# A change to a kernel

A Trainium2 kernel in Tile for eight cores. Each change is traced through the code before it is run; then its result is given, and at the end why.

## The inputs

From the reference program:

~~~python
D_MODEL = 1024
BATCH = 1
SEQ = 2048
DEPTH = 2
CHUNK = 64
PLE_DIM = 256
N_A = DEPTH // 2
N_B = DEPTH - N_A
POOL_WINDOWS = (2, 4, 8, 16)
N_POOL_GROUPS = len(POOL_WINDOWS)
POOL_GROUP_DIM = D_MODEL // N_POOL_GROUPS
POOL_WMAX = max(POOL_WINDOWS)
SB_HEADS = 16
SB_HEAD_DIM = D_MODEL // SB_HEADS
SB_SCALE = SB_HEAD_DIM ** -0.5
Q_BLOCK = 128
EPS = 1e-6
kernel_name = "yoco_pool_stickbreaking_hybrid"
_drawn_inputs = setup_float32
def setup_float32(seed: int = 0) -> dict:
    key = jax.random.key(0)
    ks = jax.random.split(key, 20)
    D, C = D_MODEL, POOL_GROUP_DIM
    f32 = jnp.float32
    def nrm(k, shape, fan_in, gain=1.0):
        return jax.random.normal(k, shape, f32) * (gain * fan_in ** -0.5)
    def gain(k, shape):
        return 1.0 + 0.05 * jax.random.normal(k, shape, f32)
    return {
        "x": jax.random.normal(ks[0], (BATCH, SEQ, D), f32),
        "p": jax.random.normal(ks[1], (DEPTH, BATCH, SEQ, PLE_DIM), f32),
        "a_norm": gain(ks[2], (N_A, D)),
        "a_w_in": nrm(ks[3], (N_A, D, 2 * D), D),
        "a_w_group": nrm(ks[4], (N_A, N_POOL_GROUPS, C, C), C),
        "a_scale": gain(ks[5], (N_A, D)),
        "a_w_out": nrm(ks[6], (N_A, D, D), D, 0.5),
        "kv_norm": gain(ks[7], (D,)),
        "w_kv": nrm(ks[8], (D, 2 * D), D),
        "k_norm": gain(ks[9], (SB_HEAD_DIM,)),
        "b_norm": gain(ks[10], (N_B, D)),
        "b_w_in": nrm(ks[11], (N_B, D, 2 * D), D),
        "b_q_norm": gain(ks[12], (N_B, SB_HEAD_DIM)),
        "b_w_out": nrm(ks[13], (N_B, D, D), D, 0.5),
        "ple_w": nrm(ks[14], (DEPTH, PLE_DIM, D), PLE_DIM, 0.5),
        "ple_gate_w": nrm(ks[15], (DEPTH, D, D), D),
    }
def setup_float32(seed=0):
    import zlib
    import numpy as np
    out = dict(_drawn_inputs(seed))
    spreads = {}
    factors = {'a_norm': 3.169,
     'a_scale': 4.426,
     'kv_norm': 6.002,
     'k_norm': 8.0,
     'b_norm': 5.954,
     'b_q_norm': 8.0}
    for name, (base, spread) in spreads.items():
        noise = np.random.default_rng([zlib.crc32(name.encode()), seed]).standard_normal(out[name].shape)
        drawn = base * np.exp(spread * noise) if base else spread * noise
        out[name] = __import__('jax').numpy.asarray(drawn.astype(out[name].dtype))
    for name, factor in factors.items():
        out[name] = (out[name] * factor).astype(out[name].dtype)
    return out
def setup_inputs():
    return {k: jnp.asarray(v).astype(jnp.bfloat16) for k, v in setup_float32(0).items()}
~~~

## The kernel

This version passes the check below.

~~~python
import numpy as np
import ml_dtypes
import concourse.bass as bass
import concourse.tile as tile
from concourse import mybir
from contextlib import ExitStack
F32 = mybir.dt.float32
BF16 = mybir.dt.bfloat16
F16 = mybir.dt.float16
I32 = mybir.dt.int32
ACT = mybir.ActivationFunctionType
ALU = mybir.AluOpType
AX = mybir.AxisListType
PSUM = bass.MemoryType.PSUM
D = 1024
KT = 8
EPS = 1e-6
NC = 8
GROUPS = [list(range(8))]
WINDOWS = (2, 4, 8, 16)
def input_shard_spec() -> dict[str, tuple]:
    return {}
def _band_tables():
    t = np.arange(128)[None, :]
    s = np.arange(128)[:, None]
    k = np.arange(16)[:, None]
    th = np.arange(16)[None, :]
    def one(first):
        main = np.zeros((128, 4, 128), np.float32)
        halo = np.zeros((32, 4, 16), np.float32)
        out = np.zeros((128, 704), np.float32)
        for g, w in enumerate(WINDOWS):
            cnt = np.minimum(t + 1, w) if first else np.full_like(t, w)
            main[:, g] = np.where((s <= t) & (s > t - w), 1.0 / cnt, 0.0) - (s == t)
            if not first:
                halo[16:, g] = np.where(k - 16 > th - w, 1.0 / w, 0.0)
        out[:, 0:512] = main.reshape(128, 512)
        out[:, 512:640] = np.eye(128)
        out[:32, 640:704] = halo.reshape(32, 64)
        return out
    return np.concatenate([one(c == 0) for c in range(NC)], axis=0)
def _const_table():
    ident = np.eye(128, dtype=np.float32)
    flip = ident[::-1].copy()
    p = np.arange(128)[:, None]
    c = np.arange(128)[None, :]
    mask = np.where(c <= p, -1e30, 0.0)
    bf = np.concatenate([ident, mask], axis=1).astype(ml_dtypes.bfloat16).view(np.uint16)
    hf = np.concatenate([ident, flip], axis=1).astype(np.float16).view(np.uint16)
    return np.concatenate([bf, hf], axis=1).view(ml_dtypes.bfloat16)
def kernel(tc: tile.TileContext, ins: dict, outs: list) -> None:
    nc = tc.nc
    out = outs[0]
    bands_d = nc.inline_tensor(_band_tables().astype(np.float16), name="bands")
    const_d = nc.inline_tensor(_const_table(), name="consts")
    pid = nc.sync.partition_id()
    outer, stage_a = ExitStack(), ExitStack()
    def pool(es, name, bufs, **kw):
        return es.enter_context(tc.tile_pool(name=name, bufs=bufs, **kw))
    cp = pool(outer, "const", 1)
    kp = pool(outer, "keep", 1)
    sp = pool(outer, "small", 2)
    b1p = pool(outer, "b1", 2)
    bk = pool(outer, "b1keep", 1)
    psB = pool(outer, "psB", 2, space=PSUM)
    wa = pool(stage_a, "wA", 1)
    aa = pool(stage_a, "actA", 1)
    psA = pool(stage_a, "psA", 3, space=PSUM)
    consts = cp.tile([128, 512], BF16, name="consts_sb")
    nc.scalar.dma_start(out=consts[:], in_=const_d[:, :])
    ident, mask = consts[:, 0:128], consts[:, 128:256]
    ident16, flip16 = consts[:, 256:384].bitcast(F16), consts[:, 384:512].bitcast(F16)
    band_sb = [cp.tile([128, 704], F16, name=f"band{h}") for h in range(2)]
    grow = cp.tile([32, 128], BF16, name="grow")
    hrow = cp.tile([2, 128], BF16, name="hrow")
    for n, src in enumerate([ins["a_norm"][0, :], ins["a_scale"][0, :], ins["b_norm"][0, :], ins["kv_norm"][:]]):
        nc.scalar.dma_start(out=grow[8 * n:8 * n + 8, :], in_=src.rearrange("(kt p) -> kt p", p=128))
    x_sb = [aa.tile([128, D], BF16, name=f"x{h}") for h in range(2)]
    xh_sb = [aa.tile([128, D], BF16, name=f"xo{h}", tag=f"sg{h}") for h in range(2)]
    warm = cp.tile([128, 1], F32, name="warm")
    nc.vector.memset(warm[:], 0.0)
    nc.scalar.activation(warm[:], warm[:], ACT.Sigmoid)
    for h in range(2):
        for q in range(1, 4):
            nc.gpsimd.memset(xh_sb[h][32 * q:32 * q + 32, :], 0.0)
    def load_x(h):
        nc.sync.dma_start(out=x_sb[h][:], in_=ins["x"][0, bass.ds(pid * 128 + 1024 * h, 128), :])
        prev = (pid + 15) % 16
        lo = prev * 128 + 96 if h == 0 else pid * 128 + 992
        nc.sync.dma_start(out=xh_sb[h][0:32, :], in_=ins["x"][0, bass.ds(lo, 32), :])
    def load_w(p_, src, cols, name, splits=1, after=None):
        w = p_.tile([128, src.shape[0] // 128, cols], BF16, tag=name, name=name)
        v = src.rearrange("(kt p) n -> p kt n", p=128)
        step = cols // splits
        for s in range(splits):
            ld = nc.sync.dma_start(out=w[:, :, s * step:(s + 1) * step], in_=v[:, :, s * step:(s + 1) * step])
            if after is not None:
                tc.add_manual_dep(ld.ins, after.ins.name,
                                  mybir.DependencyInfo(mybir.DependencyClass.Sync, mybir.DependencyReason.DATA),
                                  reason="load behind the exchange")
        return w
    load_x(0)
    nc.sync.dma_start(out=band_sb[0][:], in_=bands_d[bass.ds(pid * 128, 128), :])
    w_in = wa.tile([128, KT, 2048], BF16, name="w_in")
    w_in_v = ins["a_w_in"][0].rearrange("(kt p) n -> p kt n", p=128)
    for s in range(4):
        nc.sync.dma_start(out=w_in[:, :, s * 512:(s + 1) * 512], in_=w_in_v[:, :, s * 512:(s + 1) * 512])
        if s == 0:
            load_x(1)
            nc.sync.dma_start(out=band_sb[1][:], in_=bands_d[128:256, :])
    w_grp = wa.tile([128, 4, 2, 256], BF16, name="w_grp")
    nc.sync.dma_start(out=w_grp[:], in_=ins["a_w_group"][0].rearrange("g (ct p) d -> p g ct d", p=128))
    w_out = load_w(wa, ins["a_w_out"][0], D, "w_out", 2)
    p_sb = []
    for h in range(2):
        pt = aa.tile([128, 256], BF16, name=f"p0{h}")
        nc.sync.dma_start(out=pt[:], in_=ins["p"][0, 0, bass.ds(pid * 128 + 1024 * h, 128), :])
        p_sb.append(pt)
    for n, src in enumerate([ins["k_norm"].rearrange("(o h p) -> o h p", o=1, h=1),
                             ins["b_q_norm"].rearrange("o (h p) -> o h p", h=1)]):
        nc.sync.dma_start(out=hrow[n:n + 1, :].rearrange("o (h p) -> o h p", h=2), in_=src.to_broadcast([1, 2, 64]))
    ple0 = load_w(wa, ins["ple_w"][0], D, "ple0")
    gate0 = load_w(wa, ins["ple_gate_w"][0], D, "gate0", 2)
    w4r = bk.tile([128, KT, 512], BF16, name="w4r", tag="kv")
    w4 = kp.tile([128, KT, 512], F16, name="w4")
    for n, (src, off) in enumerate([
        (ins["b_w_in"][0], 0), (ins["w_kv"], 0), (ins["w_kv"], 1024), (ins["b_w_in"][0], 1024),
    ]):
        v = src.rearrange("(kt p) n -> p kt n", p=128)
        nc.sync.dma_start(out=w4r[:, :, n * 128:(n + 1) * 128], in_=v[:, :, bass.ds(pid * 128 + off, 128)])
    ple1 = load_w(kp, ins["ple_w"][1], D, "ple1")
    p1_sb = []
    for h in range(2):
        pt = kp.tile([128, 256], BF16, name=f"p1{h}")
        nc.sync.dma_start(out=pt[:], in_=ins["p"][1, 0, bass.ds(pid * 128 + 1024 * h, 128), :])
        p1_sb.append(pt)
    zeros = cp.tile([128, 1], F32, name="zeros")
    nc.gpsimd.memset(zeros[:], 0.0)
    gps0 = psA.tile([128, 1024], BF16, tag="d0", name="gT")
    nc.tensor.transpose(gps0[:, 0:32], grow[:], ident[0:32, 0:32])
    gains = cp.tile([128, 32], F32, name="gains")
    nc.vector.tensor_copy(gains[:], gps0[:, 0:32])
    a_norm, a_scale = gains[:, 0:8], gains[:, 8:16]
    def rsqrt(ss, n, inv, tag):
        v = sp.tile([128, n], F32, name="rs_v", tag=f"{tag}v")
        nc.vector.tensor_scalar(v[:], ss, inv, EPS, op0=ALU.mult, op1=ALU.add)
        y = sp.tile([128, n], I32, name="rs_y", tag=f"{tag}y")
        nc.vector.tensor_scalar(y[:], v[:].bitcast(I32), -0.5, float(0x5F3759DF), op0=ALU.mult, op1=ALU.add)
        yf = y[:].bitcast(F32)
        t = sp.tile([128, n], F32, name="rs_t", tag=f"{tag}t")
        for _ in range(2):
            nc.vector.scalar_tensor_tensor(t[:], yf, -0.5, v[:], op0=ALU.mult, op1=ALU.mult)
            nc.vector.tensor_tensor(t[:], t[:], yf, op=ALU.mult)
            nc.vector.scalar_tensor_tensor(yf, t[:], 1.5, yf, op0=ALU.add, op1=ALU.mult)
        return yf
    def transposes(src, perm, dst_ps, n=KT):
        for kt in range(n):
            nc.tensor.transpose(dst_ps[:, kt * 128:(kt + 1) * 128], src[:, kt * 128:(kt + 1) * 128], perm)
    class Stream:
        def __init__(self, act, ps, sfx):
            self.act, self.ps, self.sfx = act, ps, sfx
            self.n = 0
        def sb(self, shape, dtype, tag, name=None):
            self.n += 1
            return self.act.tile(shape, dtype, tag=f"{tag}{self.sfx}", name=f"{name or tag}{self.sfx}_{self.n}")
        def d(self, dtype=F32):
            self.n += 1
            return self.ps.tile([128, 512 if dtype == F32 else 1024], dtype, tag=f"d{self.sfx}",
                                name=f"d{self.sfx}_{self.n}")
    def gate_stage(S, xa, pt, ple, gate, res, ev=None, add=None):
        xab = S.sb([128, D], BF16, "xab")
        nc.scalar.copy(xab[:], xa[:])
        tps = S.d(BF16)
        transposes(xab, ident, tps)
        xaT = S.sb([128, KT, 128], BF16, "pooT")
        if ev is None:
            nc.vector.tensor_copy(xaT[:].rearrange("p a b -> p (a b)"), tps[:])
        else:
            nc.scalar.copy(xaT[:].rearrange("p a b -> p (a b)"), tps[:])
        pps = S.d(BF16)
        transposes(pt, ident, pps, 2)
        pT = S.sb([128, 2, 128], BF16, "pT")
        nc.scalar.copy(pT[:].rearrange("p a b -> p (a b)"), pps[:, 0:256])
        for n in range(2):
            sl = slice(n * 512, (n + 1) * 512)
            gps = S.d()
            for kt in range(KT):
                nc.tensor.matmul(gps[:], lhsT=xaT[:, kt, :], rhs=gate[:, kt, sl], start=kt == 0, stop=kt == KT - 1)
            sg = S.sb([128, 512], F32, "sg")
            nc.scalar.activation(sg[:], gps[:], ACT.Sigmoid)
            lps = S.d()
            for kt in range(2):
                nc.tensor.matmul(lps[:], lhsT=pT[:, kt, :], rhs=ple[:, kt, sl], start=kt == 0, stop=kt == 1)
            nc.vector.tensor_tensor(sg[:], lps[:], sg[:], op=ALU.mult)
            (add or nc.vector).tensor_tensor(res[:, sl], xa[:, sl], sg[:], op=ALU.add)
    def phase_a(h, S):
        stat = cp.tile([128, 2], F32, name=f"statA{h}")
        nc.vector.memset(stat[:], 1.0)
        junk = S.sb([128, D], BF16, "xab")
        junk2 = S.sb([128, D], BF16, "hn")
        nc.vector.tensor_tensor_reduce(junk[:], x_sb[h][:], x_sb[h][:], 1.0, 0.0, ALU.mult, ALU.add, stat[:, 0:1])
        nc.scalar.activation(junk2[0:32, :], xh_sb[h][0:32, :], ACT.Square, accum_out=stat[0:32, 1:2])
        rA = rsqrt(stat[:], 2, 1.0 / D, f"rA{h}")
        bs = S.sb([128, 704], F16, "xs")
        nc.vector.tensor_scalar(bs[:, 0:640], band_sb[h][:, 0:640], rA[:, 0:1], None, op0=ALU.mult)
        nc.vector.tensor_scalar(bs[:, 640:704], band_sb[h][:, 640:704], rA[:, 1:2], None, op0=ALU.mult)
        hpT = S.sb([128, KT, 512], F16, "hpT")
        for kt in range(KT):
            ps = S.d()
            nc.tensor.matmul(ps[:], lhsT=x_sb[h][:, kt * 128:(kt + 1) * 128], rhs=bs[:, 0:512],
                             start=True, stop=False, skip_group_check=True)
            nc.tensor.matmul(ps[:].rearrange("p (g t) -> p g t", g=4)[:, :, 0:16],
                             lhsT=xh_sb[h][:, kt * 128:(kt + 1) * 128],
                             rhs=bs[:, 640:704].rearrange("p (g t) -> p g t", g=4),
                             start=False, stop=True, skip_group_check=True)
            if kt % 2:
                nc.scalar.activation(hpT[:, kt, :], ps[:], ACT.Copy, scale=a_norm[:, kt:kt + 1])
            else:
                nc.vector.tensor_scalar(hpT[:, kt, :], ps[:], a_norm[:, kt:kt + 1], None, op0=ALU.mult)
        hT = S.sb([128, KT, 128], F16, "hT")
        for q in range(2):
            tps = S.d()
            for kt in range(4 * q, 4 * q + 4):
                nc.tensor.matmul(tps[:, (kt % 4) * 128:(kt % 4) * 128 + 128], lhsT=x_sb[h][:, kt * 128:(kt + 1) * 128],
                                 rhs=bs[:, 512:640], start=True, stop=True)
            nc.vector.tensor_tensor(hT[:, 4 * q:4 * q + 4, :], tps[:].rearrange("p (a b) -> p a b", a=4),
                                    a_norm[:, 4 * q:4 * q + 4].unsqueeze(2).to_broadcast([128, 4, 128]), op=ALU.mult)
        pooT = S.sb([128, KT, 128], F16, "pooT")
        for half in range(2):
            ps = S.d()
            for c in range(4):
                ct = half * 4 + c
                for kt in range(KT):
                    nc.tensor.matmul(ps[:, c * 128:(c + 1) * 128], lhsT=w_in[:, kt, ct * 128:(ct + 1) * 128],
                                     rhs=hpT[:, kt, (ct // 2) * 128:(ct // 2 + 1) * 128],
                                     start=kt == 0, stop=kt == KT - 1)
            nc.scalar.copy(pooT[:, half * 4:half * 4 + 4, :].rearrange("p a b -> p (a b)"), ps[:])
        zs = S.sb([128, KT, 128], F16, "zs")
        for half in range(2):
            ps = S.d()
            for c in range(4):
                ct = half * 4 + c
                for kt in range(KT):
                    nc.tensor.matmul(ps[:, c * 128:(c + 1) * 128],
                                     lhsT=w_in[:, kt, 1024 + ct * 128:1024 + (ct + 1) * 128],
                                     rhs=hT[:, kt, :], start=kt == 0, stop=kt == KT - 1)
            zsl = zs[:, half * 4:half * 4 + 4, :]
            nc.scalar.activation(zsl.rearrange("p a b -> p (a b)"), ps[:], ACT.Sigmoid)
            for c in range(4):
                ct = half * 4 + c
                nc.vector.scalar_tensor_tensor(zs[:, ct, :], ps[:, c * 128:(c + 1) * 128],
                                               a_scale[:, ct:ct + 1], zs[:, ct, :], op0=ALU.mult, op1=ALU.mult)
        yT = S.sb([128, KT, 128], F16, "hT")
        for half in range(2):
            ps = S.d()
            for c in range(4):
                dt_ = half * 4 + c
                g, dd = dt_ // 2, dt_ % 2
                for ct in range(2):
                    nc.tensor.matmul(ps[:, c * 128:(c + 1) * 128], lhsT=w_grp[:, g, ct, dd * 128:(dd + 1) * 128],
                                     rhs=pooT[:, 2 * g + ct, :], start=ct == 0, stop=ct == 1)
            nc.vector.tensor_tensor(yT[:, half * 4:half * 4 + 4, :].rearrange("p a b -> p (a b)"), ps[:],
                                    zs[:, half * 4:half * 4 + 4, :].rearrange("p a b -> p (a b)"), op=ALU.mult)
        xa = S.sb([128, D], F32, "xa")
        for n in range(2):
            ps = S.d()
            for kt in range(KT):
                nc.tensor.matmul(ps[:], lhsT=yT[:, kt, :], rhs=w_out[:, kt, n * 512:(n + 1) * 512],
                                 start=kt == 0, stop=kt == KT - 1)
            nc.vector.tensor_tensor(xa[:, n * 512:(n + 1) * 512], ps[:], x_sb[h][:, n * 512:(n + 1) * 512], op=ALU.add)
        x1 = kp.tile([128, D], F32, name=f"x1{h}")
        gate_stage(S, xa, p_sb[h], ple0, gate0, x1)
        return x1
    def phase_a_tail(h, S, x1):
        st = sp.tile([128, 1], F32, name=f"st{h}", tag=f"st{h}")
        junk = S.sb([128, D], BF16, "xab")
        nc.scalar.activation(junk[:], x1[:], ACT.Square, accum_out=st[:])
        r1 = rsqrt(st[:], 1, 1.0 / D, f"r1{h}")
        xn = S.sb([128, D], F16, "hn")
        nc.vector.tensor_scalar(xn[:], x1[:], r1[:, 0:1], None, op0=ALU.mult)
        tps = S.d(F16)
        transposes(xn, flip16, tps)
        xs = kp.tile([128, D], F16, name=f"xs{h}")
        nc.scalar.copy(xs[:], tps[:])
        return xs
    def exchange(dst, src, pattern, kind):
        with tc.collective(replica_groups=GROUPS, shared_outs=[dst], sems=1) as cc:
            (recv,) = cc.sems
            inc = cc.remote_dma_broadcast_einops(dst, src, remote_sem=recv, **{kind: pattern})
            cc.wait_inc(recv, inc, acquire=[dst], expected_ns=6500)
    for n in range(4):
        for kt in range(KT):
            gi = 16 if n in (0, 3) else 24
            nc.gpsimd.tensor_scalar(w4[:, kt, n * 128:(n + 1) * 128], w4r[:, kt, n * 128:(n + 1) * 128],
                                    gains[:, gi + kt:gi + kt + 1], 1.0, op0=ALU.mult, op1=ALU.mult)
    kv = bk.tile([128, 2, 16, 128], F16, name="kv", tag="kv")
    kT, vv = kv[:, 0], kv[:, 1]
    qp = bk.tile([128, 16, 2, 128], F16, name="qp")
    zz = bk.tile([128, 16, 128], F16, name="zz")
    qkn = [bk.tile([128, 2, 3, 128], F16, name=f"qkn{n}") for n in range(2)]
    for n in range(2):
        nc.gpsimd.memset(qkn[n][:], 0.0)
    xall = [kp.tile([128, 8, D], F16, name="xall0", tag="xall0"), None]
    x1s = [None, None]
    def rsqrt_ops(ss, n, inv, tag):
        v = sp.tile([128, n], F32, name="rs_v", tag=f"{tag}v")
        y = sp.tile([128, n], I32, name="rs_y", tag=f"{tag}y")
        t = sp.tile([128, n], F32, name="rs_t", tag=f"{tag}t")
        yf = y[:].bitcast(F32)
        ops = [
            lambda: nc.vector.tensor_scalar(v[:], ss, inv, EPS, op0=ALU.mult, op1=ALU.add),
            lambda: nc.vector.tensor_scalar(y[:], v[:].bitcast(I32), -0.5, float(0x5F3759DF), op0=ALU.mult, op1=ALU.add),
        ]
        for _ in range(2):
            ops += [
                lambda: nc.vector.scalar_tensor_tensor(t[:], yf, -0.5, v[:], op0=ALU.mult, op1=ALU.mult),
                lambda: nc.vector.tensor_tensor(t[:], t[:], yf, op=ALU.mult),
                lambda: nc.vector.scalar_tensor_tensor(yf, t[:], 1.5, yf, op0=ALU.add, op1=ALU.mult),
            ]
        return ops, yf
    class B1:
        def __init__(self, g):
            self.g = g
            self.raw = b1p.tile([128, 2, 256], F32, name=f"raw{g}", tag="raw")
            self.sq = b1p.tile([128, 2, 256], F32, name=f"sq{g}", tag="sq")
            self.ps, self.sgz = [None, None], [None, None]
        def mm(self, a, part):
            i = 2 * self.g + a
            if part == 0:
                self.ps[a] = psB.tile([128, 512], F32, tag="d", name=f"b{self.g}{a}")
            for kt in range(4 * part, 4 * part + 4):
                self.last = nc.tensor.matmul(self.ps[a][:], lhsT=xall[i // 8][:, i % 8, kt * 128:(kt + 1) * 128],
                                             rhs=w4[:, kt, :], start=kt == 0, stop=kt == KT - 1)
        def evac(self, a):
            ps, i = self.ps[a], 2 * self.g + a
            nc.scalar.copy(self.raw[:, a, :], ps[:, 0:256])
            nc.scalar.activation(self.sq[:, a, :], ps[:, 0:256], ACT.Square)
            nc.scalar.copy(vv[:, 15 - i, :], ps[:, 256:384])
            self.sgz[a] = b1p.tile([128, 128], F32, name=f"sgz{i}", tag="sgz")
            nc.scalar.activation(self.sgz[a][:], ps[:, 384:512], ACT.Sigmoid)
        def silu(self, a):
            nc.vector.tensor_tensor(zz[:, 15 - 2 * self.g - a, :], self.ps[a][:, 384:512], self.sgz[a][:], op=ALU.mult)
        def chain(self):
            ssum = sp.tile([128, 8], F32, name=f"ssum{self.g}", tag="ssum")
            ops, rr = rsqrt_ops(ssum[:], 8, 1.0 / 64, "rq")
            self.rr = rr.rearrange("p (a g) -> p a g", a=2)
            return [lambda: nc.vector.tensor_reduce(ssum[:], self.sq[:].rearrange("p a (g d) -> p (a g) d", d=64),
                                                    axis=AX.X, op=ALU.add)] + ops
        def norm(self, eng):
            qk = qkn[self.g % 2]
            for a in range(2):
                flat = qk[:, a].rearrange("p b c -> p (b c)")
                eng.tensor_tensor(
                    flat.rearrange("p (g d) -> p g d", d=64)[:, 0:4:3, :],
                    self.raw[:, a, 0:128].rearrange("p (g d) -> p g d", d=64),
                    self.rr[:, a, 0:2].unsqueeze(2).to_broadcast([128, 2, 64]), op=ALU.mult)
                eng.tensor_tensor(
                    qk[:, a, 2, :].rearrange("p (g d) -> p g d", d=64),
                    self.raw[:, a, 128:256].rearrange("p (g d) -> p g d", d=64),
                    self.rr[:, a, 2:4].unsqueeze(2).to_broadcast([128, 2, 64]), op=ALU.mult)
        def transpose(self):
            self.tps = psB.tile([128, 1024], F16, tag="d", name=f"bt{self.g}")
            for a in range(2):
                for w in range(3):
                    nc.tensor.transpose(self.tps[:, (a * 4 + w) * 128:(a * 4 + w + 1) * 128],
                                        qkn[self.g % 2][:, a, w, :], ident16)
        def place(self):
            t4 = self.tps[:].rearrange("p (a w t) -> p a w t", a=2, w=4)
            for a in range(2):
                slot = 15 - 2 * self.g - a
                nc.scalar.copy(qp[:, slot], t4[:, a, 0:2, :])
                self.placed = nc.scalar.activation(kT[:, slot, :], t4[:, a, 2, :], ACT.Copy, scale=gqk[:])
        def project_now(self):
            for a in range(2):
                self.mm(a, 0)
                self.mm(a, 1)
                self.evac(a)
                self.silu(a)
            for op in self.chain():
                op()
            self.norm(nc.vector)
    S0, S1 = Stream(aa, psA, "0"), Stream(aa, psA, "1")
    x1s[0] = phase_a(0, S0)
    xs0 = phase_a_tail(0, S0, x1s[0])
    hps = psB.tile([128, 1024], BF16, tag="d", name="hT_")
    nc.tensor.transpose(hps[:, 0:2], hrow[:], ident[0:2, 0:2])
    hg = cp.tile([128, 2], F32, name="hg")
    nc.vector.tensor_copy(hg[:], hps[:, 0:2])
    gqk = cp.tile([128, 1], F32, name="gqk")
    nc.vector.tensor_tensor(gqk[:], hg[:, 0:1], hg[:, 1:2], op=ALU.mult)
    exchange(xall[0][:], xs0[:], "R p f -> S p R f", "repeat")
    x1s[1] = phase_a(1, S1)
    b1s = [B1(0)]
    b1s[0].project_now()
    with tc.issue_after(b1s[0].last.ins):
        xs1 = phase_a_tail(1, S1, x1s[1])
    stage_a.close()
    rt = dict(reuse_waits="tile")
    bp = pool(outer, "B", 1, **rt)
    pP = pool(outer, "attP", 4, **rt)
    pa = pool(outer, "att", 4, **rt)
    fp = pool(outer, "fin", 1, **rt)
    psT = pool(outer, "psT", 2, space=PSUM, **rt)
    psO = pool(outer, "psO", 1, space=PSUM, **rt)
    psL = pool(outer, "psL", 3, space=PSUM, **rt)
    xall[1] = bp.tile([128, 8, D], F16, name="xall1", tag="xall1")
    exchange(xall[1][:], xs1[:], "R p f -> S p R f", "repeat")
    ysends = [bp.tile([128, 8, 128], F16, name=f"ys{h}") for h in range(2)]
    yrecvs = [bp.tile([128, 8, 128], F16, name=f"yr{h}") for h in range(2)]
    def final(h):
        S = Stream(fp, psB, "")
        xb = S.sb([128, D], F32, "xa")
        for n in range(2):
            ps = S.d()
            for kt in range(KT):
                nc.tensor.matmul(ps[:], lhsT=yrecvs[h][:, kt, :], rhs=b_out[:, kt, n * 512:(n + 1) * 512],
                                 start=kt == 0, stop=kt == KT - 1)
            nc.vector.tensor_tensor(xb[:, n * 512:(n + 1) * 512], ps[:], x1s[h][:, n * 512:(n + 1) * 512], op=ALU.add)
        res = S.sb([128, D], BF16, f"res{h}")
        gate_stage(S, xb, p1_sb[h], ple1, gate1, res, *((nc.scalar, nc.gpsimd) if h == 0 else ()))
        every = (kp, bp)[h].tile([128, 8, D], BF16, name=f"every{h}", tag=f"xall{h}")
        exchange(every[:], res[:], "R p f -> S p R f", "repeat")
        nc.sync.dma_start(out=out[0, h * 1024:(h + 1) * 1024, :].rearrange("(r p) f -> p r f", p=128), in_=every[:])
    def split(n, most):
        k = -(-n // most)
        return [n // k + (1 if x < n % k else 0) for x in range(k)]
    class Tile16:
        def __init__(self, i):
            self.i, self.slot, self.nblk = i, 15 - i, i + 1
            self.P, self.ops, self.first = [None, None], None, None
            self.a, self.aT, self.tps = {}, {}, {}
        def logits(self, hd, b0, nb):
            if b0 == 0:
                self.P[hd] = pP.tile([128, 2049], F32, name=f"P{self.i}{hd}", tag="P")
                nc.gpsimd.memset(self.P[hd][:, 0:1], 1.0)
            w, sl = nb * 128, self.slot + b0
            l = psL.tile([128, 512], F32, tag="l", name="l")
            nc.tensor.matmul(l[:, 0:w], lhsT=qp[:, self.slot, hd, :],
                             rhs=kT[:, sl:sl + nb, :].rearrange("p a b -> p (a b)"),
                             start=True, stop=b0 > 0, skip_group_check=True)
            if b0 == 0:
                nc.tensor.matmul(l[:, 0:128], lhsT=ident, rhs=mask, start=False, stop=True, skip_group_check=True)
            nc.scalar.activation(l[:, 0:w], l[:, 0:w], ACT.Sigmoid, scale=-0.125)
            return l
        def scan(self, hd, b0, nb, l):
            w, p0, P = nb * 128, b0 * 128, self.P[hd]
            nc.vector.tensor_tensor_scan(P[:, p0 + 1:p0 + w + 1], l[:, 0:w], zeros[:].to_broadcast([128, w]),
                                         1.0 if b0 == 0 else P[:, p0:p0 + 1], op0=ALU.mult, op1=ALU.add)
        def sub(self, hd, done, n):
            W, c0, P = n * 128, done * 128, self.P[hd]
            a = pa.tile([128, 1024], F16, name=f"a{self.i}{hd}{done}", tag="a")
            nc.gpsimd.tensor_tensor(a[:, 0:W], P[:, c0:c0 + W], P[:, c0 + 1:c0 + W + 1], op=ALU.subtract)
            self.a[hd, done] = a
        def flip(self, hd, done, n):
            tps = psT.tile([128, 1024], F16, tag="t", name="t")
            a = self.a[hd, done]
            for b in range(n):
                nc.tensor.transpose(tps[:, b * 128:(b + 1) * 128], a[:, b * 128:(b + 1) * 128], ident16)
            aT = pa.tile([128, 1024], F16, name=f"aT{self.i}{hd}{done}", tag="aT")
            nc.scalar.copy(aT[:, 0:n * 128], tps[:, 0:n * 128])
            self.aT[hd, done] = aT
        def pv(self, hd, done, n):
            if self.ops is None:
                self.ops = psO.tile([128, 128], F32, tag="o", name=f"o{self.i}")
            aT = self.aT[hd, done]
            for b in range(n):
                mm = nc.tensor.matmul(self.ops[:, hd * 64:hd * 64 + 64], lhsT=aT[:, b * 128:(b + 1) * 128],
                                      rhs=vv[:, self.slot + done + b, hd * 64:hd * 64 + 64],
                                      start=self.first is None, stop=done + b == self.nblk - 1, skip_group_check=True)
                if self.first is None:
                    self.first = mm
                elif done + b == 0:
                    tc.add_manual_dep(mm.ins, self.first.ins.name,
                                      mybir.DependencyInfo(mybir.DependencyClass.NoSync, mybir.DependencyReason.DATA),
                                      reason="the first matmul clears the bank's written bits")
        def gate(self):
            self.yrow = pa.tile([128, 128], F16, name=f"yrow{self.i}", tag="yrow")
            nc.vector.tensor_tensor(self.yrow[:], self.ops[:], zz[:, self.slot, :], op=ALU.mult)
        def turn(self):
            self.ty = psT.tile([128, 1024], F16, tag="t", name="ty")
            nc.tensor.transpose(self.ty[:, 0:128], self.yrow[:], flip16)
        def send(self):
            nc.vector.tensor_copy(ysends[self.i // 8][:, self.i % 8, :], self.ty[:, 0:128])
    pieces, start_of = [], {}
    for i in range(16):
        start_of[i] = len(pieces)
        tile_i, done = Tile16(i), 0
        for n in split(i + 1, 8):
            b0 = done
            parts = split(n, 4)
            for x, nb in enumerate(parts):
                for hd in range(2):
                    pieces.append((tile_i, hd, b0, nb, (done, n) if x == len(parts) - 1 else None))
                b0 += nb
            done += n
    N = len(pieces)
    at = {}
    def later(k, fn, *args):
        at.setdefault(k, []).append((fn, args))
    def place_b1(g, steps, chain0, per, t_step):
        box = []
        def quarter(x):
            if x == 0:
                box.append(B1(g))
                b1s.append(box[0])
            box[0].mm(x // 2, x % 2)
        for x, k in enumerate(steps):
            later(k, quarter, x)
            if x % 2:
                later(k + 1, lambda a: box[0].evac(a), x // 2)
                later(k + 2, lambda a: box[0].silu(a), x // 2)
        ops = []
        later(chain0, lambda: ops.extend(box[0].chain()))
        k = chain0
        for x in range(9):
            later(k, lambda x: ops[x](), x)
            if x % per == per - 1:
                k += 1
        later(k + 1, lambda: box[0].norm(nc.gpsimd))
        later(t_step, lambda: box[0].transpose())
        later(t_step + 1, lambda: box[0].place())
    for g in range(1, 3):
        b1s.append(B1(g))
        b1s[g].project_now()
        b1s[g - 1].transpose()
        b1s[g - 1].place()
    b_out = load_w(bp, ins["b_w_out"][0], D, "b_out", after=b1s[1].placed)
    gate1 = load_w(bp, ins["ple_gate_w"][1], D, "gate1", after=b1s[1].placed)
    later(3, lambda: b1s[2].transpose())
    later(4, lambda: b1s[2].place())
    place_b1(3, [0, 1, 2, 4], 6, 3, 12)
    place_b1(4, [5, 6, 7, 8], 11, 2, 20)
    place_b1(5, [10, 12, 14, 16], 19, 1, 32)
    place_b1(6, [20, 22, 24, 26], 29, 1, 42)
    place_b1(7, [30, 33, 36, 39], 42, 1, 56)
    later(start_of[8] + 9, lambda: exchange(yrecvs[0][:], ysends[0][:], "R p S f -> S p R f", "rearrange"))
    with tc.manual_schedule(engines={mybir.EngineType.PE, mybir.EngineType.Activation, mybir.EngineType.DVE,
                                     mybir.EngineType.Pool}):
        ls = {}
        for k in range(-2, N + 12):
            if k + 2 < N:
                t, hd, b0, nb, _ = pieces[k + 2]
                ls[k + 2] = t.logits(hd, b0, nb)
            if 0 <= k < N:
                t, hd, b0, nb, end = pieces[k]
                t.scan(hd, b0, nb, ls.pop(k))
                if end is not None:
                    t.sub(hd, *end)
                    later(k + 3 + hd, t.flip, hd, *end)
                    later(k + 4 + hd, t.pv, hd, *end)
                    if hd == 1 and sum(end) == t.nblk:
                        later(k + 6, t.gate)
                        later(k + 7, t.turn)
                        later(k + 8, t.send)
            for fn, args in at.pop(k, []):
                fn(*args)
        assert not at, at
    final(0)
    exchange(yrecvs[1][:], ysends[1][:], "R p S f -> S p R f", "rearrange")
    final(1)
    outer.close()
~~~

## The check

Each version is built for the chip and then run in the instruction-level simulator with its race detector on. The run must end, and the outputs must be finite and agree with the reference within bounds. A version can fail by a data race, a semaphore race, a deadlock, NaN or inf, wrong values, a read of memory that it has not written, or a refusal by the build. The simulator fills memory that was never written with NaN and refuses most reads of bytes that still belong to an earlier tile. Tile gives a tile its slot at its first write; tiles of one tag take their slots in the order in which the code first writes them, while other ready work may be reordered; a deadlock over slots is found when the kernel is built.

## Change 1, to the kernel above

~~~diff
--- before.py
+++ after.py
@@ -398,7 +398,7 @@
     rt = dict(reuse_waits="tile")
     bp = pool(outer, "B", 1, **rt)
     pP = pool(outer, "attP", 4, **rt)
-    pa = pool(outer, "att", 4, **rt)
+    pa = pool(outer, "att", 5, **rt)
     fp = pool(outer, "fin", 1, **rt)
     psT = pool(outer, "psT", 2, space=PSUM, **rt)
     psO = pool(outer, "psO", 1, space=PSUM, **rt)
@@ -480,7 +480,7 @@
             self.ty = psT.tile([128, 1024], F16, tag="t", name="ty")
             nc.tensor.transpose(self.ty[:, 0:128], self.yrow[:], flip16)
         def send(self):
-            nc.vector.tensor_copy(ysends[self.i // 8][:, self.i % 8, :], self.ty[:, 0:128])
+            nc.scalar.copy(ysends[self.i // 8][:, self.i % 8, :], self.ty[:, 0:128])
     pieces, start_of = [], {}
     for i in range(16):
         start_of[i] = len(pieces)
@@ -516,23 +516,23 @@
             later(k, lambda x: ops[x](), x)
             if x % per == per - 1:
                 k += 1
-        later(k + 1, lambda: box[0].norm(nc.gpsimd))
+        later(k + (per < 9), lambda: box[0].norm(nc.gpsimd if g > 2 else nc.vector))
         later(t_step, lambda: box[0].transpose())
         later(t_step + 1, lambda: box[0].place())
-    for g in range(1, 3):
-        b1s.append(B1(g))
-        b1s[g].project_now()
-        b1s[g - 1].transpose()
-        b1s[g - 1].place()
-    b_out = load_w(bp, ins["b_w_out"][0], D, "b_out", after=b1s[1].placed)
-    gate1 = load_w(bp, ins["ple_gate_w"][1], D, "gate1", after=b1s[1].placed)
-    later(3, lambda: b1s[2].transpose())
-    later(4, lambda: b1s[2].place())
-    place_b1(3, [0, 1, 2, 4], 6, 3, 12)
-    place_b1(4, [5, 6, 7, 8], 11, 2, 20)
-    place_b1(5, [10, 12, 14, 16], 19, 1, 32)
+    b1s.append(B1(1))
+    b1s[1].project_now()
+    b1s[0].transpose()
+    b1s[0].place()
+    b_out = load_w(bp, ins["b_w_out"][0], D, "b_out", after=b1s[0].placed)
+    gate1 = load_w(bp, ins["ple_gate_w"][1], D, "gate1", after=b1s[0].placed)
+    later(0, lambda: b1s[1].transpose())
+    later(0, lambda: b1s[1].place())
+    place_b1(2, [-2, -1, 0, 1], 3, 9, 4)
+    place_b1(3, [2, 3, 4, 5], 7, 3, 12)
+    place_b1(4, [6, 7, 8, 9], 12, 2, 19)
+    place_b1(5, [11, 13, 15, 17], 20, 1, 32)
     place_b1(6, [20, 22, 24, 26], 29, 1, 42)
-    place_b1(7, [30, 33, 36, 39], 42, 1, 56)
+    place_b1(7, [29, 32, 35, 38], 41, 1, 56)
     later(start_of[8] + 9, lambda: exchange(yrecvs[0][:], ysends[0][:], "R p S f -> S p R f", "rearrange"))
     with tc.manual_schedule(engines={mybir.EngineType.PE, mybir.EngineType.Activation, mybir.EngineType.DVE,
                                      mybir.EngineType.Pool}):
@@ -546,12 +546,13 @@
                 t.scan(hd, b0, nb, ls.pop(k))
                 if end is not None:
                     t.sub(hd, *end)
-                    later(k + 3 + hd, t.flip, hd, *end)
-                    later(k + 4 + hd, t.pv, hd, *end)
+                    later(k + (3 if t.i > 3 else 4) + hd, t.flip, hd, *end)
+                    later(k + (4 if t.i > 3 else 6) + hd, t.pv, hd, *end)
                     if hd == 1 and sum(end) == t.nblk:
-                        later(k + 6, t.gate)
-                        later(k + 7, t.turn)
-                        later(k + 8, t.send)
+                        e = k if t.i > 3 else k + 2
+                        later(e + 6, t.gate)
+                        later(e + 7, t.turn)
+                        later(e + 8, t.send)
             for fn, args in at.pop(k, []):
                 fn(*args)
         assert not at, at
~~~

### Trace

**1. The hunks.**
- `pa` bufs 4 to 5: tags `a`, `aT`, `yrow`.
- `send`: the PSUM-to-SBUF copy of `ty` moves from DVE to ACT.
- `place_b1`: `norm` at `k + (per < 9)`, on DVE for g=2.
- Group 2 moves from `project_now` into the steps. Group 1's transpose and place move to step 0, the `b_out`/`gate1` loads hang on `b1s[0].placed`, and groups 3 to 5 and 7 get new steps. This touches psB tag `d` (2 banks), `raw`, `sq`, `sgz`, `qkn`.
- Tiles 0 to 3: flip one step later, pv and gate/turn/send two later. This touches psO (1 bank) and psT (2 banks).

**2. Space.** The 5 KiB margin is close, so bytes per partition.
- const about 4672; keep 8192+4096+1024+8192+4096+16384 = 41984; small 18 tags × 64 = 1152; b1 9216; b1keep 23552. Sum 80576.
- B 57344; attP 4 × 8224 = 32896; att 5 × 4352 = 21760; fin 14848. Sum 126848.
- Total 207424 against about 208 KiB. Stage A is larger: 80576 + 73728 + 58112 = 212416. It fits. PSUM stays 2+2+1+3 = 8 banks.

**3. Is every block placed before its logits?** Pieces per tile: 2 for tiles 0–3, 4 for tiles 4–7, 6 for tile 8, 8 for each of 9–15. Starts: tile 2 at 4, tile 4 at 8, tile 6 at 16, tile 8 at 24, tile 10 at 38, tile 12 at 54, tile 14 at 70; N = 86. `t.logits` runs two steps early.
- Place steps: g1 0, g2 5, g3 13, g4 20, g5 33, g6 43, g7 57.
- First needs: 2, 6, 14, 22, 36, 52, 68. All are met, and `vv` and `zz` of each group are written before place.

**4. Group 2 inside one step.** Quarters run at -2, -1, 0, 1; evac at 0 and 2; silu at 1 and 3. `at[3]` holds silu a1, then the chain, then nine ops, since `per` 9 advances k only after x=8. So `norm` lands at 4+0. `at[4]` holds norm first and transpose second, by order of `later` calls. The loop begins at -2, so those keys are popped. `b1s[1]` exists before the loop and `g` is a parameter, so each lambda sees its own group. `norm(nc.vector)` takes SBUF operands, all starting at partition 0.

**5. psB tag `d`, two banks.** Are there more than two live tiles?
- Step -2: b20 takes a bank after group 1's and bt0's reads.
- Step 0: bt1 takes the other; `place` of g1 on ACT frees it, then b21 is written in the same step. That place follows only sigmoid 2, whose logits precede b21 on PE.
- Step 2: b30 takes b20's bank (silu at 1). Step 4: bt2 takes b21's (silu at 3).
- Step 4 also first-writes b31 while b30 is live until silu at step 5 and bt2 until place at step 5.

Does that stop? PE stands at b31. ACT's place of g2 follows sigmoid 7, whose logits follow b31 on PE, so bt2's bank cannot come first. The other bank can: silu a0 of g3 on DVE needs evac a0, which on ACT follows only sigmoid 6, issued before b31. DVE ahead of it has scans 4 and 5 (logits of steps 2 and 3) and norm g2. None needs b31, so b30 frees and PE continues.

**6. psB from there on.** b40 at 6 uses bt2's bank; b41 at 8 uses b31's (silu 7); b50 at 11 uses b40's (silu 9); bt3 at 12 uses b41's (silu 11); b51 at 15 uses bt3's (place 13); bt4 at 19 uses b50's (silu 15); b60 at 20 follows silu 19; b61 at 24 uses bt4's. b70 at 29, bt5 at 32, b71 at 35, bt6 at 42 and bt7 at 56 all find a free bank.

**7. Reuse of `raw`, `sq`, `qkn`.** raw4 is written at 8 after norm g2 at 4; raw5 at 14 after norm g3 at 11; raw6 at 23 after 17; raw7 at 33 after norm g5 at 30. `qkn` for norms g3, g4, g5, g6, g7 at 11, 17, 30, 39, 51 follows transposes at 0, 4, 12, 19, 32. In order throughout.

**8. psO, one bank.** For tile i ≤ 3, pv runs at 2i+6 and 2i+8, gate at 2i+9. Tile i+1's first pv is at 2i+8, so it waits on PE for a gate one step later.
- Tile 1 at step 8 waits for gate 0 at 9. DVE before that gate: scan 9, g3's ops and silu g4 a0, whose evac is early in step 8 and reads b40, finished at 7. No dependence on the stopped pv.
- Tile 1's gate at 11: silu g4 a1 needs evac at 10, ahead of step 10's aT copies on ACT.
- Boundary 3 to 4: tile 4 has pieces 8–11, pv at 14 and 16. `at[14]` holds tile 3's hd1 pv (appended at 7) before tile 4's hd0 (appended at 10). Gate 3 at 15 sits behind scan 15 and silu g5 a0, evac at 14; both are reachable.
- Tile 5's first pv at 18 follows gate 4 at 17. One `first_mm` per tile stays first on PE. The page on PSUM in the Trainium skill says matmuls complete in program order, which suits that.

**9. Tags `a`, `aT`, `t`, `P`.** The seventh `a` (step 6) reuses tile 0 hd1's, flipped at 6: Pool waits for PE, whose work before that flip needs nothing from this sub. The sixth reuses one flipped at 4. At most about four `aT` are live. `P` index 8 at step 6 reuses one subtracted at 4. Between turn and send one psT bank is held by `ty`; flips pass through the other via ACT copies that precede send and do not need it.

**10. `send` and loads.** ACT may read PSUM and write F16 to SBUF. Tile 7 ends at piece 23, so send is at 31, before the exchange at 33. Tile 15's send is at 93, inside the range ending at 97, so `assert not at` holds. `placed` is set by `b1s[0].place()` before the loads name it; earlier stage A bytes are covered by pool tracking with `reuse_waits="tile"`, whose internals are not printed.

**11. Weighing.** No fault was found. The riskiest new access is b31's first write at step 4 with both psB banks held; `later(k + 2, lambda a: box[0].silu(a), x // 2)` on DVE frees b30 without PE's help. The forecast is a pass, with the residual risk a slot deadlock.

Verdict before the run: it passes the check (chance of passing: 86 in 100).

### Result

The version passed the check.

## Why change 1 passed

A near version read memory that it had not written, or went out of bounds:

~~~text
concourse.bass_interp.WorkerFailure: Worker process crashed during simulation: 1 (exit code 1), 2 (exit code 1)
Worker 1 raised RuntimeError: Attempt to read data for sbuf tensor qp_224 (id: 31) accessed memory that's uninitialized
(The other workers' errors are in this exception's `raised`, and on stderr.)
~~~

From that version to this one:

~~~diff
--- before.py
+++ after.py
@@ -517,5 +517,5 @@
             if x % per == per - 1:
                 k += 1
-        later(k + 1, lambda: box[0].norm(nc.gpsimd if g > 2 else nc.vector))
+        later(k + (per < 9), lambda: box[0].norm(nc.gpsimd if g > 2 else nc.vector))
         later(t_step, lambda: box[0].transpose())
         later(t_step + 1, lambda: box[0].place())
@@ -528,5 +528,5 @@
     later(0, lambda: b1s[1].transpose())
     later(0, lambda: b1s[1].place())
-    place_b1(2, [-2, -1, 0, 1], 3, 5, 5)
+    place_b1(2, [-2, -1, 0, 1], 3, 9, 4)
     place_b1(3, [2, 3, 4, 5], 7, 3, 12)
     place_b1(4, [6, 7, 8, 9], 12, 2, 19)
~~~

The deciding place is group 2's placement; group 3 has the same one-step margin, 13 against 14, and is the same in both versions. Tile 4 starts at piece 8, so `t.logits` reads `qp[:, 11]` at step 6, ahead of that step's `at.pop` list. Group 2 must therefore be placed by step 5.

`place_b1(2, [-2, -1, 0, 1], 3, 9, 4)` does this. All nine operations run at step 3. `norm` follows at `k + (per < 9)`, which is 4, ahead of the transpose in the same list. `place` comes at 5.

The near version's `3, 5, 5` ran five operations at step 3 and four at step 4, `norm` and the transpose at 5, and `place` at 6. In step 6 the logits are written first, so the matmul's `lhsT=qp[:, self.slot, hd, :]` comes before any write of slot 11. The message reports uninitialized `qp_224`. It names no slot or step, but the lines that differ move only group 2, since `per < 9` adds 1 for every other group. Tile 4's logits at step 6 are the only read of that group's slots of `qp` that is written before a `place` at step 6; tile 5's come at step 10.

Both hunks are needed. The new arguments with the old `k + 1` would put the transpose at 4 before `norm` at 5 (not run).

The rule that decides the case comes from the code: a block must be placed in a step earlier than the one whose logits read it, because a read written before its producer has nothing to wait for.

On a chip. No chip run of this version is shown, and a pass in the simulator leaves that open.

The trace in hindsight. Step 3 decided it: group 2 placed at 5 against a first need at 6. Step 4 closed the other half, with `norm` ahead of the transpose in `at[4]`. Step 11 ranked the b31 bank wait as the riskiest access, while the near version failed at the one-step margin that step 3 had closed. The pass settles, for the builder and simulator, the slot-deadlock doubts of steps 5, 6, 8 and 9. It also settles the stage A fit of step 2, 212416 bytes of about 208 KiB. Step 10 leaned on the unprinted internals of `reuse_waits="tile"`.

To carry over. When a producer is moved into a step-indexed schedule, compute its last write's step against the first read's step, including the order inside one step: here the logits are written before the `at` list, so placement in the same step is too late.
